# A change to a kernel

A Trainium2 kernel in raw Bass. Each change is traced through the code before it is run; then its result is given, and at the end why.

## The inputs

From the reference program:

~~~python
D_MODEL = 1024
BATCH = 1
SEQ = 1024
DEPTH = 2
N_MIXERS = 2
EXPAND = 2
D_INNER = EXPAND * D_MODEL
POOL_WINDOWS = (2, 4, 8, 16)
N_POOL_GROUPS = len(POOL_WINDOWS)
POOL_GROUP_DIM = D_INNER // N_POOL_GROUPS
SB_HEADS = 16
SB_QK_DIM = 64
SB_V_DIM = D_INNER // SB_HEADS
SB_QK_WIDTH = SB_HEADS * SB_QK_DIM
Q_BLOCK = 128
RMS_EPS = 1e-6
N_POOL_LAYERS = (DEPTH + 1) // 2
N_SB_LAYERS = DEPTH // 2
DEPTH_2 = 1
CHUNK = 64
N_MIXERS_2 = 3
N_LAYERS_A = len(range(0, DEPTH_2, N_MIXERS_2))
N_LAYERS_B = len(range(1, DEPTH_2, N_MIXERS_2))
N_LAYERS_C = len(range(2, DEPTH_2, N_MIXERS_2))
D_FF = 4 * D_MODEL
CONV_W = 4
GDN_DK = 128
GDN_DV = 128
GDN_HEADS = D_MODEL // GDN_DK
GDN_QK = GDN_HEADS * GDN_DK
GDN_V = GDN_HEADS * GDN_DV
GDN_CONV_CH = 2 * GDN_QK + GDN_V
GDN_IN = GDN_CONV_CH + GDN_V + 2 * GDN_HEADS
S5_GROUP = 16
S5_GROUPS = D_MODEL // S5_GROUP
S5_STATE = 64
M2_INNER = 2 * D_MODEL
M2_HEAD_DIM = 64
M2_HEADS = M2_INNER // M2_HEAD_DIM
M2_GROUPS = 8
def setup_inputs(seed=0):
    out = dict(first_inputs(seed))
    for name, value in second_inputs(seed + 1).items():
        if name != "x":
            out[name + "_2"] = value
    return out
def setup_inputs(seed=0):
    import zlib
    import numpy as np
    out = dict(_drawn_inputs(seed))
    spreads = {}
    factors = {'pool_scale': 4.441,
     'norm_mix_g_2': 3.075,
     'norm_mlp_g_2': 11.326,
     'gdn_o_norm_g_2': 17.82,
     'final_norm_g_2': 7.672}
    for name, (base, spread) in spreads.items():
        noise = np.random.default_rng([zlib.crc32(name.encode()), seed]).standard_normal(out[name].shape)
        drawn = base * np.exp(spread * noise) if base else spread * noise
        out[name] = __import__('jax').numpy.asarray(drawn.astype(out[name].dtype))
    for name, factor in factors.items():
        out[name] = (out[name] * factor).astype(out[name].dtype)
    return out
~~~

## The kernel

This version passes the check below. Parts that the changes do not touch are left out, as marked.

~~~python
import concourse.bass as bass
from concourse import mybir
from concourse.alu_op_type import AluOpType as ALU
from contextlib import ExitStack, contextmanager
import numpy as np
F32, F32R = mybir.dt.float32, mybir.dt.float32r
ACT = mybir.ActivationFunctionType
P = 128
S, D, DI = 1024, 1024, 2048
HALF = 512
KC, TT = D // P, S // P
GROUPS, WINDOWS = 4, (2, 4, 8, 16)
PAD = max(WINDOWS)
# ... lines 14 to 17 left out
    def add(self, k=1):
        self.n += k
        return self.value()
    def value(self, ahead=0):
        v = self.base + self.n + ahead
        assert v > 0 or self.turn is None
        return v if self.turn is None else self.turn * self.per + v
# ... lines 25 to 42 left out
def build(nc, t, out):
    ctx = ExitStack()
    with ctx:
        at = [16640]
        def place(name, shape, dt=F32, offset=None):
            size = int(np.prod(shape[1:])) * 4
            if offset is None:
                offset = at[0]
                at[0] += (size + 31) // 32 * 32
            assert offset + size <= 229344, (name, offset + size)
            return nc.alloc_sbuf_tensor_at(name, shape, dt, offset=offset)
        def sem(name):
            return ctx.enter_context(nc.semaphore(name))
        raw = [place(f"weights_raw_{s}", [P, KC * P]) for s in range(2)]
# ... lines 57 to 63 stand in the diff
        A_hi = place("state_a_hi", [P, KC, S], F32R)
        A_lo = place("state_a_lo", [P, KC, S], F32R)
        free0 = at[0]
# ... lines 67 to 98 left out
        hacc_o = place("stream_again", [P, KC, S])
# ... lines 100 to 102 left out
        out_nat = nc.alloc_sbuf_tensor_at("out_natural", [P, TT, D], F32, offset=free0 + KC * S * 4)
        KB = 1024
        a0, b0, tail0 = A_hi.manual_sbuf_range[0], free0 + KC * S * 4, free0 + 3 * KC * S * 4
        BLOCKS = ("b11", "b21", "b22", "t3", "t1", "t2", "t4")
        PRODUCTS = ("b11", "t2", "t3", "t1", "b21", "t4", "b22")
# ... lines 108 to 115 left out
        first_stage = nc.alloc_sbuf_tensor_at("relu_blocks_staged", [P, 3, 2, HALF], F32R, offset=a0 + 16 * KB)
        second_stage = nc.alloc_sbuf_tensor_at("relu_sums_staged", [P, 4, 2, HALF], F32R, offset=a0 + 32 * KB)
        first_stage_f, second_stage_f = (x[:, :, :, :].bitcast(F32) for x in (first_stage, second_stage))
        r_first = nc.alloc_sbuf_tensor_at("relu_first", [P, S], F32, offset=a0 + 28 * KB)
        down_hi = [nc.alloc_sbuf_tensor_at(f"down_weights_hi_{s}", [P, HALF], F32R, offset=a0 + (48 + 2 * s) * KB) for s in range(3)]
        down_lo_w = [nc.alloc_sbuf_tensor_at(f"down_weights_lo_{s}", [P, HALF], F32R, offset=a0 + (54 + 2 * s) * KB) for s in range(3)]
        WH = [x[:, :] for x in down_hi] + [x[:, c:c + HALF] for x in w_hi for c in (0, HALF)]
        WL = [x[:, :] for x in down_lo_w] + [x[:, c:c + HALF] for x in w_lo for c in (0, HALF)]
        row_sum = [nc.alloc_sbuf_tensor_at(f"down_weights_row_sum_{s}", [P, HALF], F32, offset=a0 + (60 + 2 * s) * KB) for s in range(2)]
# ... lines 125 to 133 stand in the diff
        x_sum = nc.alloc_sbuf_tensor_at("x_square_sum", [P, TT], F32, offset=pool_lo.manual_sbuf_range[0] + 3 * D * 4)
        pool_sum, pool_square = pool_hi.manual_sbuf_range[0] + 2 * S * 4, pool_lo.manual_sbuf_range[0] + 2 * S * 4
        pool_sum = nc.alloc_sbuf_tensor_at("pool_square_sum", [P, S], F32, offset=pool_sum)
        pool_square = [nc.alloc_sbuf_tensor_at(f"pool_square_{s}", [P, S], F32, offset=pool_square + s * S * 4) for s in range(2)]
# ... lines 138 to 145 left out
        vn, kd, Dm, QD, NT, X, XT, oT = (place(n, [P, TT, P]) for n in
# ... lines 147 to 172 left out
        psum = ctx.enter_context(nc.psum_tensor("banks", [P, 8, HALF], F32))
# ... lines 174 to 194 left out
        PRE = {n: i + 1 for i, n in enumerate(["ones", "zeros", "eps", "ab0", "ab1", "ax", "cl", "sp", "decay", "g", "G", "Gn", "bn", "gl", "dl", "neg"])}
        PRA = {n: i + 1 for i, n in enumerate(["alog", "exp", "ln", "beta", "kdec", "cd", "eg"])}
# ... lines 197 to 201 left out
        pool_chunk, pool_squared, pool_summed, pool_mean = sem("pool_chunk_final"), sem("pool_squared"), sem("pool_summed"), sem("pool_mean")
        mix_chunk, mix_squared, mix_summed, mix_mean = sem("mix_chunk_final"), sem("mix_squared"), sem("mix_summed"), sem("mix_mean")
# ... lines 204 to 211 stand in the diff
        p_pe, p_dve, p_act, p_pool = sem("prep_products"), sem("prep_vector"), sem("prep_scalar"), sem("prep_masked")
        row_landed, silu_in, silu_done, conv_step = sem("row_landed"), sem("silu_in"), sem("silu_done"), sem("conv_step")
# ... lines 214 to 220 left out
        down_done, down_copied, down_taken, down_added = sem("down_products"), sem("first_product_copied"), sem("down_products_taken"), sem("shared_sum_added")
# ... lines 222 to 232 left out
        class Events:
# ... lines 234 to 245 left out
            def did(self, name, ins):
                kind = 0 if (self.mine, 0) in EVENTS and name in EVENTS[self.mine, 0][1] else 1
                s, names = EVENTS[self.mine, kind]
                assert names[self.next[kind] % len(names)] == name, (name, names[self.next[kind] % len(names)])
                self.next[kind] += 1
                ins.then_inc(s, 1)
        HOPS = 34
        MEAN_BANK = 1
        DOWN = [(j, x) for x in PRODUCTS for j in (0, 1)] + [(j, x) for j in (2, 3) for x in PRODUCTS]
        DOWN_AT = {y: q for q, y in enumerate(DOWN)}
        TAKEN_AT = {y: n for n, y in enumerate(y for y in DOWN if y[1] != "b11")}
        SUMS_AT = {y: n for n, y in enumerate((j, s) for j, x in DOWN for s in {"b11": ("s1", "s3", "s2"), "b21": ("s4",)}.get(x, ()))}
# ... lines 258 to 265 stand in the diff
            lower, upper = slice(0, HALF), slice(HALF, 2 * HALF)
            return {"b11": first[:, lower], "t2": first[:, lower], "t3": second[:, lower], "t1": row_sum[j % 2][:, :],
                    "b21": first[:, upper], "t4": second[:, upper], "b22": first[:, upper]}[x]
# ... lines 269 to 278 left out
        EARLY = {10: (0,), 11: (1,)}
        def step_of(n):
# ... lines 281 to 287 stand in the diff
        w_in0, w_out0 = rows(t["pool_w_in"]), rows(t["pool_w_out"])
        w_grp = t["pool_w"].rearrange("a g (k p) n -> p (a g k) n", p=P)
# ... lines 290 to 295 left out
        def _(sp):
            def load_x(j):
                sp.dma_start(x_in[:, 2 * j:2 * j + 2, :], x_nat[:, 2 * j:2 * j + 2, :]).then_inc(x_landed[j], 16)
            def vec(dst, src, landed=consts_landed):
                sp.dma_start(dst, src, allow_slow_non_contiguous=True).then_inc(landed, 16)
# ... lines 301 to 311 left out
            def vec2(dst, src):
                sp.dma_start(dst, src, allow_slow_non_contiguous=True).then_inc(c_consts, 16)
# ... lines 314 to 334 left out
            vec(gains[:, 0, :], t["norm_g"][0].rearrange("(k p) -> p k", p=P), gain_landed)
# ... lines 336 to 339 left out
            load_x(3)
            vec(gains[:, 1, :], t["norm_g"][1].rearrange("(k p) -> p k", p=P))
# ... lines 342 to 348 stand in the diff
                load_pair(g + 1, 0)
            load_group(GROUPS - 1, True)
# ... lines 351 to 512 left out
            def store_blocks(n):
                for w, (ready, part, staged) in enumerate(((2, slice(0, 3), first_stage_f), (4, slice(3, 7), second_stage_f))):
                    sp.wait_ge(relu_lo, 4 * n + ready)
                    sp.dma_start(r_dram[part, :, n, :, :].rearrange("i p w n -> p i w n"), staged).then_inc(relu_stored[w], 16)
# ... lines 517 to 520 left out
            def load_block(g, x):
                for w, part in enumerate(block_parts(x)):
                    sp.dma_start(part.bitcast(F32), r_dram[BLOCKS.index(x), :, 4 * g:4 * g + 4, w, :]).then_inc(block_landed[x], 16)
# ... lines 524 to 546 left out
            load_block(0, "b21")
            store_blocks(15)
            for w, x in enumerate(("t4", "b22")):
                sp.wait_ge(relu_stored[w], 16 * 16)
                load_block(0, x)
            for g in range(4):
                for j, last in ((2, 0), (3, 1)):
                    sp.wait_ge(down_split_lo, N_DOWN * g + DOWN_AT[last, "b22"] + 1)
                    load_down(g, j)
                if g < 3:
                    for j, last in ((0, 2), (1, 3)):
                        sp.wait_ge(down_split_lo, N_DOWN * g + DOWN_AT[last, "b22"] + 1)
                        load_down(g + 1, j)
# ... lines 560 to 567 stand in the diff
        N_CONSTS = 11 + GROUPS * (PAD + 1)
        @block.gpsimd
        def _(pool):
            pool.memset(ident[:, :], 0.0).then_inc(consts_made, 1)
            pool.memset(mean_of[:, :], 1.0 / D).then_inc(consts_made, 1)
            pool.memset(eps_col[:, 0:1], EPS).then_inc(consts_made, 1)
            pool.memset(eps_col[:, 1:2], EPS * EPS).then_inc(consts_made, 1)
            pool.memset(eps_col[:, 2:3], 0.0).then_inc(consts_made, 1)
            pool.wait_ge(consts_made, 5)
            pool.affine_select(out=ident[:, :], in_=ident[:, :], compare_op=ALU.not_equal, fill=1.0, base=0,
# ... lines 578 to 602 left out
            def sum_squares(chunk, squared, summed, total, square):
                pool.wait_ge(chunk, 1)
                pool.memset(total[:, :], 0.0).then_inc(summed, 1)
                for c in range(KC - 1):
                    pool.wait_ge(squared, c + 1)
                    pool.wait_ge(summed, c + 1)
                    pool.tensor_tensor(total[:, :], total[:, :], square[c % len(square)][:, :], ALU.add).then_inc(summed, 1)
            for c in range(TT):
                pool.wait_ge(x_squared, c + 1)
                pool.tensor_tensor(x_diag[:, c, :], ident[:, :], x_sum[:, c:c + 1].to_broadcast([P, P]), ALU.mult).then_inc(x_diagonal, 1)
# ... lines 613 to 624 left out
            def weigh(n):
# ... lines 626 to 628 left out
                ins = pool.tensor_tensor(b, b, left[c][:, HALF - w + 1:HALF + 1], ALU.mult)
                if k == 1:
# ... lines 631 to 633 left out
                    ins = pool.tensor_copy(left[c][:, HALF:HALF + 1], left[c][:, HALF - w:HALF - w + 1])
                if k == 2:
# ... lines 636 to 638 left out
                    ins = pool.memset(left[c][:, HALF:HALF + 1], 1.0)
# ... lines 640 to 698 left out
            def invert_blocks():
# ... lines 700 to 702 left out
                for j in range(1, BLK - 1):
# ... lines 704 to 707 left out
                    pool.tensor_tensor(t, Xb[:, j + 1:, j:j + 1].to_broadcast([TT * P // BLK, below, j]),
                                       Xb[:, j:j + 1, 0:j].to_broadcast([TT * P // BLK, below, j]), ALU.mult).then_inc(block_step, 1)
# ... lines 710 to 735 left out
                ev.head = e
                head()
# ... lines 738 to 744 stand in the diff
            st_lo, sq, nd = Tally(), Tally(), Tally()
            ph, yh = Tally(), Tally()
            def gemm(kc, cols, rhs, ready=None):
# ... lines 748 to 750 left out
                for m in range(cols):
                    for h in range(2):
                        bank = half.fixed % 4
# ... lines 754 to 776 left out
            def first_part(slot, h, k):
                bank, at = 2 * slot + h, k * P
# ... lines 779 to 813 left out
            def pool_out_by_halves(rhs):
# ... lines 815 to 817 left out
                for r in range(2):
                    for m in range(2):
                        for h in range(2):
                            bank = (base + 2 * m + h) % 4
# ... lines 822 to 848 left out
            def gemm_part(part_tile, h, k0, k1, rhs, end=KC):
                slot, bank = part_tile % 2, half.fixed % 2
# ... lines 851 to 1049 left out
            def out2_tile(between):
# ... lines 1051 to 1053 left out
                for first, end in ((0, OUT_K), (OUT_K, KC)):
                    for h in range(2):
                        bank = (half.fixed + h) % 4
# ... lines 1057 to 1194 left out
            for h in range(2):
                for w in range(2):
                    slot, bank = (tile.fixed + w) % 2, half.fixed % 4
# ... lines 1198 to 1200 left out
                    for k in range(KC):
                        hi, lo = Bs(k, slice(h * HALF, h * HALF + HALF))
                        whi, wlo = w_hi[slot][:, k * P:k * P + P], w_lo[slot][:, k * P:k * P + P]
                        pe.matmul(psum[:, bank, :], whi, hi, start=(k == 0), stop=False)
                        pe.matmul(psum[:, bank, :], whi, lo, start=False, stop=False)
# ... lines 1206 to 1251 stand in the diff
                copied.add(4)
            down("first")
# ... lines 1254 to 1266 stand in the diff
            sdone, nd, npe = Tally(), Tally(), Tally()
            gi, pi, yi = Tally(), Tally(), Tally()
            def split_weights(done):
# ... lines 1270 to 1274 left out
                act.activation(w_hi[slot][:, :], raw[slot][:, :], ACT.Copy).then_inc(weights_hi, 1)
            def root(dst, mean, which):
                act.activation(dst, mean, ACT.Ln, bias=eps_col[:, which:which + 1]).then_inc(norm_act, 1)
                act.wait_ge(norm_act, nd.add())
                act.activation(dst, dst, ACT.Exp, scale=-0.5).then_inc(norm_act, 1)
# ... lines 1280 to 1284 left out
            for n in range(2 * KC):
                k, hs = n % KC, slice(n // KC * HALF, n // KC * HALF + HALF)
                act.wait_ge(x_copied, n + 1)
                act.activation(A_hi[:, k, hs], hacc[:, k, hs], ACT.Copy, scale=gains[:, 0, k:k + 1]).then_inc(state_hi, 1)
                if n % 2:
# ... lines 1290 to 1293 left out
                    act.activation(x_square[c % 2][:, :], x_in[:, c, :], ACT.Square, accum_out=x_sum[:, c:c + 1]).then_inc(x_squared, 1)
# ... lines 1295 to 1297 left out
            act.wait_ge(consts_landed, 16 * N_CONST_DMA)
            def group(last, first=False):
                for step in range(14):
# ... lines 1301 to 1308 left out
                    if step < 8 and step % 2 == 0:
                        act.wait_ge(pooled_in, pi.add())
                        act.activation(pool_hi[:, step // 2, :], win[0][:, PAD:], ACT.Copy).then_inc(pooled_hi_done, 1)
# ... lines 1312 to 1314 left out
                    elif step == 8 or step == 9:
                        for c in range(2):
# ... lines 1317 to 1319 left out
                            act.activation((yA_hi, pool_hi)[step - 8][:, c, :], gated[:, 2 * (step - 8) + c, :], ACT.Copy).then_inc(y_hi_done, 1)
                    if last and step == 9:
                        act.preload_act_table_set(LN_EXP)
                    for c in range(2 * (step - 10), 2 * (step - 10) + 2) if last and step >= 10 else ():
                        act.wait_ge(pool_chunk, c + 1)
                        act.activation(A_hi[:, c, :], hacc[:, c, :], ACT.Copy, scale=gains[:, 1, c:c + 1]).then_inc(state_hi, 1)
# ... lines 1326 to 1415 left out
            for c in range(KC):
# ... lines 1417 to 1420 left out
                for w in range(2):
                    if c >= 2:
                        act.wait_ge(mid_summed, 2 * c - 3 + w)
                    act.activation((squares_o if c else y_stage)[w][:, :], hacc_o[:, c, :], ACT.Square,
                                   scale=gains[:, 2, c:c + 1] if w else 1.0).then_inc(mid_squared, 1)
# ... lines 1426 to 1465 left out
            def norm_roots(which):
                squares = (qn, k_next)["qk".index(which)]
                for h in range(2):
                    ev.wait("pe", f"{which}_sum{h}")
                    ev.did(f"{which}_ln{h}", act.activation(squares[:, 4 * h:4 * h + 4, :].rearrange("p c n -> p (c n)"), psum[:, 7, :], ACT.Ln,
                                                            bias=eps_col[:, 0:1], scale=float(D)))
# ... lines 1472 to 1543 left out
            act.activation(kdec_s[:, :, :], kdec_s[:, :, :], ACT.Exp).then_inc(pre_act, 1)
            act.activation(cd_s[:, :, :], glast[:, :, :], ACT.Exp).then_inc(pre_act, 1)
            act.activation(eg_s[:, :, :], Gn[:, :, :], ACT.Exp).then_inc(pre_act, 1)
# ... lines 1547 to 1567 left out
            def next_state(i):
                c = CHUNK_ORDER[i]
                act.wait_ge(mix_chunk, i + 1)
                act.activation(B_hi[:, c, :], hacc_o[:, c, :], ACT.Copy, scale=gains[:, 4, c:c + 1]).then_inc(state_hi, 1)
                act.wait_ge(mix_summed, i + 1)
                act.activation(mix_square[:, :], hacc_o[:, c, :], ACT.Square).then_inc(mix_squared, 1)
            split_weights(halves.value())
            halves.add(8)
            for i in range(KC):
                next_state(i)
                if i in (2, 4, 5):
                    split_weights(halves.value())
# ... lines 1580 to 1587 stand in the diff
                    act.wait_ge(bank_full, halves.value(0 if b >= 5 else -1))
                if x == "b11":
                    act.wait_ge(down_landed[j % 2], came[j % 2].value(64 * over + 32 * (j // 2 + 1)))
                elif x == "t2":
                    act.wait_ge(down_sums, sums.value(N_SUMS * over + SUMS_AT[j, "s2"] + 1))
                elif x == "b22":
                    act.wait_ge(down_sums, sums.value(N_SUMS * over + SUMS_AT[j, "s4"] + 1))
                act.activation(WH[b % 7], down_source(j, x), ACT.Copy).then_inc(down_split_hi, 1)
# ... lines 1596 to 1598 left out
            root(inv[:, :], two_banks(4), 0)
            def up_pair(last=False):
# ... lines 1601 to 1604 left out
                if last:
                    halves.add(2)
                    for b in range(6):
                        down_weights_hi(b, True)
                act.wait_ge(relu_in, ri.add(2))
                act.activation(first_stage[:, 0, 0, :], r_first[:, 0:HALF], ACT.Copy).then_inc(relu_hi, 1)
                act.activation(first_stage[:, 1:3, 0, :], first_stage_f[:, 1:3, 1, :], ACT.Copy).then_inc(relu_hi, 1)
                for part in (0, 2):
                    act.wait_ge(relu_sums, rs.add(2))
                    act.activation(second_stage[:, part:part + 2, 0, :], second_stage_f[:, part:part + 2, 1, :], ACT.Copy).then_inc(relu_hi, 1)
            for n in range(4):
                up_pair()
            with turns(act, 2, [(tile, 8), (landed[0], 64), (landed[1], 64), (halves, 16), (ri, 8), (rs, 16)]):
                for n in range(4):
# ... lines 1619 to 1656 stand in the diff
            tile, half = Tally(), Tally()
            sth, npe, nact = Tally(), Tally(), Tally()
            gs, phd, yhd = Tally(), Tally(), Tally()
            def chain(ins):
                ins.then_inc(dve_step, 1)
# ... lines 1662 to 1666 left out
            def take():
                bank = half.fixed % 4
# ... lines 1669 to 1697 left out
            dve.wait_ge(consts_landed, 16 * N_CONST_DMA)
# ... lines 1699 to 1704 left out
            def group(g, last, first=False):
                for s in range(14):
                    if s >= 8 or s % 2 == 0:
                        split_weights()
                    if s < 8 and s % 2 == 0:
                        for h in range(2):
# ... lines 1711 to 1713 left out
                            ins = dve.tensor_tensor(xb[:, PAD + h * HALF:PAD + h * HALF + HALF], src, inv[:, h * HALF:h * HALF + HALF], ALU.mult)
# ... lines 1715 to 1717 left out
                        for d in range(4):
                            dst = win[d % 2]
# ... lines 1720 to 1727 left out
                        ins = dve.scalar_tensor_tensor(out=win[0][:, PAD:], in0=win[1][:, PAD:], scalar=win_inv[:, bass.ds(g, 1)],
# ... lines 1729 to 1734 left out
                    elif s < 8:
                        for h in range(2):
                            src = take()
                            ins = dve.tensor_tensor(gated[:, s // 2, h * HALF:h * HALF + HALF], src, inv[:, h * HALF:h * HALF + HALF], ALU.mult)
# ... lines 1739 to 1741 left out
                    elif s < 10:
                        if s == 8:
                            dve.wait_ge(gate_silu, gs.add(4))
                        for m in range(2):
                            c = 2 * (s - 8) + m
                            for h in range(2):
                                src = take()
                                dst = gated[:, c, h * HALF:h * HALF + HALF]
                                ins = dve.scalar_tensor_tensor(out=dst, in0=src, scalar=pscale[:, bass.ds(g * 4 + c, 1)], in1=dst, op0=ALU.mult, op1=ALU.mult)
# ... lines 1751 to 1753 left out
                    else:
                        for c in (2 * (s - 10), 2 * (s - 10) + 1):
                            for h in range(2):
                                src = take()
                                dst = hacc[:, c, h * HALF:h * HALF + HALF]
# ... lines 1759 to 1793 left out
            def take2():
                bank = half.fixed % 2
# ... lines 1796 to 1893 left out
            with turns(dve, 4, [(tile, 2), (half, 4), (ysh, 2), (back[0], 16), (back[1], 16)]) as i:
                for m in range(2):
# ... lines 1896 to 1900 left out
                    for h in range(2):
                        src = take()
                        dst = hacc_o[:, bass.ds(2 * i + m, 1), h * HALF:h * HALF + HALF].rearrange("p a n -> p (a n)")
                        dve.tensor_tensor(dst, dst, src, ALU.add).then_inc(bank_free, 1)
            for c in range(KC):
                split_weights()
                for h in range(2):
                    src = take()
                    dst = hacc_o[:, c, h * HALF:h * HALF + HALF]
# ... lines 1910 to 1952 left out
            did("sp", dve.tensor_tensor(sp8[:, :], sp8[:, :], gT8[:, :], ALU.max))
# ... lines 1954 to 1962 left out
            def tap(dst, i, which, done=conv_done):
# ... lines 1964 to 1967 left out
                else:
                    dve.wait_ge(conv_step, cst.value())
                    ins = dve.scalar_tensor_tensor(out=dst[:, :], in0=xc[:, i:i + S], scalar=w, in1=dst[:, :], op0=ALU.mult, op1=ALU.add)
# ... lines 1971 to 2030 left out
            def add_to(hacc, m, h, src):
                dst = hacc[:, m, h * HALF:h * HALF + HALF]
# ... lines 2033 to 2179 left out
            for i in range(5, KC):
# ... lines 2181 to 2183 left out
                dve.wait_ge(stream_back[c % 2], back[c % 2].add(16))
                take_chunk(i)
# ... lines 2186 to 2193 stand in the diff
                first, second = down_raw[j % 2]
                if x == "b11":
                    dve.tensor_tensor(row_sum[j % 2][:, :], second[:, 0:HALF], second[:, HALF:2 * HALF], ALU.add).then_inc(down_sums, 1)
                    dve.wait_ge(down_sums, sums.value(N_SUMS * over + SUMS_AT[j, "s1"] + 1))
                    dve.tensor_tensor(second[:, 0:HALF], first[:, 0:HALF], second[:, 0:HALF], ALU.subtract).then_inc(down_sums, 1)
                    dve.wait_ge(down_split_lo, rounded.value(b + 1))
                    dve.wait_ge(down_sums, sums.value(N_SUMS * over + SUMS_AT[j, "s3"] + 1))
                    dve.tensor_tensor(first[:, 0:HALF], row_sum[j % 2][:, :], first[:, 0:HALF], ALU.subtract).then_inc(down_sums, 1)
                elif x == "b21":
                    dve.wait_ge(down_split_lo, rounded.value(b + 1))
                    dve.tensor_tensor(first[:, HALF:2 * HALF], first[:, HALF:2 * HALF], first[:, 0:HALF], ALU.subtract).then_inc(down_sums, 1)
            split_weights()
            dve.wait_ge(norm_act, nact.add(2))
            def evict(w, h):
                src = take()
                hs = slice(h * HALF, h * HALF + HALF)
                dve.tensor_tensor(first_stage_f[:, 1 + h, 1, :] if w else r_first[:, hs], src, inv[:, hs], ALU.mult).then_inc(bank_free, 1)
# ... lines 2211 to 2214 left out
            def up_pair(first=False, last=False):
# ... lines 2216 to 2242 left out
                t3, t1, t2, t4 = (second_stage_f[:, s, 1, :] for s in range(4))
                if not first:
                    dve.wait_ge(relu_stored[1], rst.value())
                dve.tensor_tensor(t1, r12, r11, ALU.subtract).then_inc(relu_sums, 1)
                dve.tensor_tensor(t3, r22, r12, ALU.subtract).then_inc(relu_sums, 1)
                dve.wait_ge(relu_sums, rs.value(1))
                dve.tensor_tensor(t2, r22, t1, ALU.subtract).then_inc(relu_sums, 1)
                dve.wait_ge(relu_sums, rs.value(3))
                dve.tensor_tensor(t4, r21, t2, ALU.subtract).then_inc(relu_sums, 1)
                dve.wait_ge(relu_sums, rs.add(4))
                if last:
                    down_weights_lo(5)
# ... lines 2255 to 2258 left out
                for stage, stage_f, part in ((first_stage, first_stage_f, 1), (second_stage, second_stage_f, 0), (second_stage, second_stage_f, 2)):
                    dve.wait_ge(relu_hi, rh.add())
                    dve.tensor_tensor(stage[:, part:part + 2, 1, :], stage_f[:, part:part + 2, 1, :], stage_f[:, part:part + 2, 0, :], ALU.subtract).then_inc(relu_lo, 1)
# ... lines 2262 to 2264 left out
            with turns(dve, 2, [(tile, 8), (half, 16), (rin, 8), (rh, 16), (rs, 16), (rst, 64)]):
                for n in range(4):
# ... lines 2267 to 2284 stand in the diff
                    dve.tensor_tensor(u, v, bank, ALU.add).then_inc(down_taken, 1)
                    dve.wait_ge(down_taken, mine)
                    for c in (c12, c21):
                        dve.tensor_tensor(c, c, u, ALU.add).then_inc(down_added, 1)
                elif x == "t3":
                    dve.tensor_tensor(v, u, bank, ALU.add).then_inc(down_taken, 1)
# ... lines 2291 to 2326 stand in the diff
        'gdn_w_out_2', 'final_norm_g_2']
_OUTS = [((1, 1024, 1024), 'float32')]
# ... lines 2329 to 2344 left out
~~~

## The check

Each version is built for the chip and then run in the instruction-level simulator with its race detector on. The run must end, and the outputs must be finite and agree with the reference within bounds. A version can fail by a data race, a semaphore race, a deadlock, NaN or inf, wrong values, a read of memory that it has not written, or a refusal by the build. The simulator fills memory that was never written with NaN and refuses most reads of bytes that still belong to an earlier tile.

## Change 1, to the kernel above

~~~diff
--- before.py
+++ after.py
@@ -57,7 +57,7 @@
         w_hi = [place(f"weights_hi_{s}", [P, KC * P], F32R) for s in range(2)]
         w_lo = [place(f"weights_lo_{s}", [P, KC * P], F32R) for s in range(2)]
         inv = place("inv_rms", [P, S])
-        gains = place("norm_gains", [P, 6, KC])
+        gains = place("norm_gains", [P, 5, KC])
         ident = place("identity", [P, P])
         mean_of = place("mean_matrix", [P, P])
         eps_col = place("eps_column", [P, 3])
@@ -125,9 +125,11 @@
         down_raw = [[nc.alloc_sbuf_tensor_at(f"down_weights_raw_{s}", [P, KC * P], F32, offset=tail0 + 4 * s * KB) for s in range(2)], raw]
         first_product = [nc.alloc_sbuf_tensor_at(f"first_product_{s}", [P, HALF], F32, offset=tail0 + (8 + 4 * s) * KB) for s in range(2)]
         shared_sum = [nc.alloc_sbuf_tensor_at(f"shared_sum_{s}", [P, HALF], F32, offset=tail0 + (10 + 4 * s) * KB) for s in range(2)]
-        last_square = nc.alloc_sbuf_tensor_at("last_square", [P, S], F32, offset=tail0 + 12 * KB)
-        last_sum = nc.alloc_sbuf_tensor_at("last_square_sum", [P, S], F32, offset=inv.manual_sbuf_range[0])
-        inv_col = nc.alloc_sbuf_tensor_at("inv_rms_by_token", [P, TT], F32, offset=tail0 + 16 * KB)
+        last_square = nc.alloc_sbuf_tensor_at("last_square", [P, 4, P], F32, offset=tail0 + 12 * KB)
+        last_gain = nc.alloc_sbuf_tensor_at("last_gain_row", [P, KC, P], F32, offset=inv.manual_sbuf_range[0])
+        row_squares = nc.alloc_sbuf_tensor_at("row_squares_by_chunk", [P, TT, KC], F32, offset=tail0 + 16 * KB)
+        row_square = nc.alloc_sbuf_tensor_at("row_squares", [P, TT], F32, offset=tail0 + 16 * KB + 256)
+        inv_col = nc.alloc_sbuf_tensor_at("inv_rms_by_token", [P, TT], F32, offset=tail0 + 16 * KB + 288)
         mix_sum, mix_square = squares_o
         x_square = [nc.alloc_sbuf_tensor_at(f"x_square_{s}", [P, D], F32, offset=pool_lo.manual_sbuf_range[0] + s * D * 4) for s in range(2)]
         x_diag = nc.alloc_sbuf_tensor_at("x_square_sum_diagonal", [P, TT, P], F32, offset=pool_lo.manual_sbuf_range[0] + 2 * D * 4)
@@ -204,8 +206,8 @@
         mid_chunk, mid_squared, mid_summed, mid_mean, mid_means_joined = (sem(n) for n in
             ("mid_chunk_final", "mid_squared", "mid_summed", "mid_mean", "mid_means_joined"))
         conv_in_zeroed = sem("conv_in_zeroed")
-        last_chunk, last_squared, last_summed, last_mean = sem("last_chunk_final"), sem("last_squared"), sem("last_summed"), sem("last_mean")
-        last_scaled, last_turned, last_copied, last_root = sem("last_gained"), sem("last_turned"), sem("last_copied"), sem("last_root")
+        last_squared, last_summed, last_gain_landed = sem("last_squared"), sem("last_squares_summed"), sem("last_gain_landed")
+        last_turned, last_copied, last_root = sem("last_turned"), sem("last_copied"), sem("last_root")
         out_by_dve, out_by_act = sem("out_scaled_by_vector"), sem("out_scaled_by_scalar")
         blocks_saved, blocks_back, inverse_saved, x_blocks = sem("blocks_saved"), sem("blocks_back"), sem("inverse_saved"), sem("x_blocks")
         block_step, row_asked = sem("block_step"), sem("row_asked")
@@ -258,8 +260,18 @@
         DOWN_BANK = {"b11": 0, "b21": 0, "t2": 1, "t3": 2, "t4": 2, "t1": 3, "b22": 3}
         PAIR_IN_BANKS = {0: 3, 1: 1, 2: 0, 3: 2}
         LEAD, N_DOWN, N_TAKEN, N_SUMS = 6, len(DOWN), len(TAKEN_AT), len(SUMS_AT)
-        LAST_ORDER = (0, 4, 1, 5, 2, 6, 7, 3)
-        def down_bank(j, x):
+        DOWN_LAST = DOWN[:14] + [(j, x) for j in (2, 3) for x in ("b11", "t2", "t3", "b21", "t4")] + [(j, x) for x in ("t1", "b22") for j in (2, 3)]
+        LAST_AT = {y: n for n, y in enumerate(y for y in DOWN_LAST if y[1] != "b11")}
+        TURNS = {14: [(0, 0)], 15: [(4, 0)], 16: [(1, 0)], 17: [(5, 0)], 18: [(0, 1)], 19: [(2, 0)], 20: [(6, 0)], 21: [(4, 1)],
+                 22: [(1, 1), (5, 1)], 23: [(3, 0)], 24: [(7, 0)], 25: [(6, 1)], 26: [(7, 1)], 27: [(2, 1)], 28: [(3, 1)]}
+        TURN_AT = {y: n for n, y in enumerate(y for q in sorted(TURNS) for y in TURNS[q])}
+        def last_product(c, h):
+            return c % 4, (("b21", "b22"), ("t4", "t1"))[c // 4][h]
+        def down_list(kind):
+            return (DOWN_LAST, LAST_AT) if kind == "last" else (DOWN, TAKEN_AT)
+        def down_bank(j, x, kind="mid"):
+            if kind == "last" and j == 3 and x in ("t1", "b22"):
+                return DOWN_BANK["b11"]
             return 4 * (j == 1) + DOWN_BANK[x]
         def down_source(j, x):
             first, second = down_raw[j % 2]
@@ -281,7 +293,7 @@
             k, c = n % NS // 4, n % 4
             return k, c, HALF if k == 2 else c * P + P, (0, 1, 1)[k], (0, 1, 0)[k]
         H2 = SB_HEADS // 2 - 1
-        N_CONST_DMA = 6
+        N_CONST_DMA = 5
         x_nat = t["x"].rearrange("b (t p) d -> p (b t) d", p=P)
         def rows(w):
             return w.rearrange("a (k p) n -> p (a k) n", p=P)
@@ -342,7 +354,6 @@
             vec(gains[:, 2, :], t["norm_f"].rearrange("(k p) -> p k", p=P))
             vec(gains[:, 3, :], t["norm_mix_g_2"][0].rearrange("(k p) -> p k", p=P))
             vec(gains[:, 4, :], t["norm_mlp_g_2"][0].rearrange("(k p) -> p k", p=P))
-            vec(gains[:, 5, :], t["final_norm_g_2"].rearrange("(k p) -> p k", p=P))
             vec(pscale[:, :], t["pool_scale"][0].rearrange("(k p) -> p k", p=P))
             with turns(sp, GROUPS - 1, [(tile, 14)]) as g:
                 load_group(g)
@@ -560,8 +571,10 @@
                     for x in PRODUCTS:
                         sp.wait_ge(down_done, N_DOWN * g + DOWN_AT[3, x] + 1)
                         load_block(g + 1, x)
-            for by, n, c in ((out_by_dve, 1, 0), (out_by_act, 1, 5), (out_by_dve, 2, 1), (out_by_dve, 3, 2), (out_by_act, 2, 6),
-                             (out_by_dve, 4, 3), (out_by_act, 3, 7), (out_by_dve, 5, 4)):
+                if g == 0:
+                    sp.dma_start(last_gain[:, :, :].rearrange("p k n -> p (k n)"), t["final_norm_g_2"].partition_broadcast(P)).then_inc(last_gain_landed, 16)
+            for by, n, c in ((out_by_dve, 1, 0), (out_by_dve, 2, 1), (out_by_dve, 3, 2), (out_by_dve, 4, 3),
+                             (out_by_dve, 5, 4), (out_by_act, 1, 7), (out_by_dve, 6, 5), (out_by_dve, 7, 6)):
                 sp.wait_ge(by, n)
                 sp.dma_start(out_rows[:, c, :], out_nat[:, c, :]).then_inc(out_stored, 16)
             sp.wait_ge(out_stored, 16 * TT)
@@ -738,7 +751,6 @@
             ev.head = HEADS - 2
             head()
             sum_squares(mix_chunk, mix_squared, mix_summed, mix_sum, [mix_square])
-            sum_squares(last_chunk, last_squared, last_summed, last_sum, [last_square])
         @block.tensor
         def _(pe):
             tile, half = Tally(), Tally()
@@ -1206,46 +1218,60 @@
                         last = pe.matmul(psum[:, bank, :], wlo, hi, start=False, stop=(k == KC - 1))
                     last.then_inc(bank_full, 1)
             tile.add(2)
-            def turn_chunk(i):
-                c = LAST_ORDER[i]
-                pe.wait_ge(last_scaled, i + 1)
-                if i >= 2:
-                    pe.wait_ge(last_copied, i - 1)
-                for t in range(TT):
-                    last = pe.transpose(psum[:, 4 + 2 * (i % 2) + t // 4, (t % 4) * P:(t % 4) * P + P], hacc_o[:, c, t * P:t * P + P], ident[:, :])
+            def turn_half(c, h):
+                e = TURN_AT[c, h]
+                pe.wait_ge(down_taken, taken.value(LAST_AT[last_product(c, h)] + 1))
+                if e == 0:
+                    pe.wait_ge(down_taken, taken.value(LAST_AT[1, "b22"] + 1))
+                if e >= 4:
+                    pe.wait_ge(last_copied, e - 3)
+                    pe.wait_ge(last_squared, e - 3)
+                for t in range(4):
+                    last = pe.transpose(psum[:, 4 + e % 4, t * P:t * P + P], hacc_o[:, c, (4 * h + t) * P:(4 * h + t + 1) * P], ident[:, :])
                 last.then_inc(last_turned, 1)
             split, landed, taken, copied = Tally(), Tally(), Tally(), Tally()
             def down(kind):
-                turn_at = {16: 0, 17: 1, 20: 2, 21: 3, 24: 4, 25: 5} if kind == "last" else {}
-                for q, (j, x) in enumerate(DOWN):
+                products, taken_at = down_list(kind)
+                for q, (j, x) in enumerate(products):
                     before = PAIR_IN_BANKS[j]
                     def wait_taken(pair, product):
-                        pe.wait_ge(down_taken, taken.value(TAKEN_AT[pair, product] + 1 - N_TAKEN * (pair == before and j < 2)))
+                        if pair == before and j < 2:
+                            pe.wait_ge(down_taken, taken.value(TAKEN_AT[pair, product] + 1 - N_TAKEN))
+                        else:
+                            pe.wait_ge(down_taken, taken.value(taken_at[pair, product] + 1))
                     pe.wait_ge(down_split_lo, split.value(q + 1))
                     if j == 0:
                         pe.wait_ge(block_landed[x], landed.value(32))
                     if kind == "first" and j == 0 and x in ("b11", "t2", "t3", "t1"):
                         pe.wait_ge(bank_free, half.value(1 + (DOWN_BANK[x] - half.fixed) % 4))
                     elif x in ("b11", "t3", "t1"):
-                        if kind != "first" or j != 1:
+                        if kind == "last" and (j, x) == (3, "t1"):
+                            wait_taken(3, "b21")
+                        elif kind == "last" and (j, x) == (2, "t1"):
+                            wait_taken(0, "b22")
+                        elif kind != "first" or j != 1:
                             wait_taken(before, {"b11": "b21", "t3": "t4", "t1": "b22"}[x])
                     elif x == "b21":
                         pe.wait_ge(down_copied, copied.value(j + 1))
                     elif x in ("t4", "b22"):
-                        pe.wait_ge(down_taken, taken.value(TAKEN_AT[j, {"t4": "t3", "b22": "t1"}[x]] + 1))
-                    bank, onto = down_bank(j, x), x in ("b21", "t4", "b22")
+                        pe.wait_ge(down_taken, taken.value(taken_at[j, {"t4": "t3", "b22": "t1"}[x]] + 1))
+                    bank, onto = down_bank(j, x, kind), x in ("b21", "t4", "b22")
                     blk_hi, blk_lo = block_parts(x)
                     for k in range(4):
+                        if kind == "last" and q == N_DOWN - 1 and k == 2:
+                            for y in TURNS[q]:
+                                turn_half(*y)
                         whi, wlo = WH[q % 7][:, k * P:k * P + P], WL[q % 7][:, k * P:k * P + P]
                         hi, lo = blk_hi[:, k, :], blk_lo[:, k, :]
                         pe.matmul(psum[:, bank, :], whi, hi, start=(k == 0 and not onto), stop=False, skip_group_check=True)
                         pe.matmul(psum[:, bank, :], whi, lo, start=False, stop=False, skip_group_check=True)
                         last = pe.matmul(psum[:, bank, :], wlo, hi, start=False, stop=(k == 3), skip_group_check=True)
                     last.then_inc(down_done, 1)
-                    if q in turn_at:
-                        if turn_at[q] == 1:
-                            pe.wait_ge(down_taken, taken.value(TAKEN_AT[1, "b22"] + 1))
-                        turn_chunk(turn_at[q])
+                    for y in TURNS.get(q, ()) if kind == "last" and q < N_DOWN - 1 else ():
+                        turn_half(*y)
+                if kind == "last":
+                    for y in TURNS[N_DOWN]:
+                        turn_half(*y)
                 split.add(N_DOWN)
                 landed.add(32)
                 taken.add(N_TAKEN)
@@ -1254,13 +1280,6 @@
             with turns(pe, 2, [(split, N_DOWN), (landed, 32), (taken, N_TAKEN), (copied, 4)]):
                 down("mid")
             down("last")
-            turn_chunk(6)
-            for part, x in enumerate((last_sum, last_square)):
-                pe.wait_ge(*((last_squared, KC) if part else (last_summed, KC)))
-                for c in range(TT):
-                    last = pe.matmul(psum[:, MEAN_BANK, c:c + 1], x[:, c * P:c * P + P], mean_of[:, 0:1], start=(part == c == 0), stop=(part == 1), skip_group_check=True)
-            last.then_inc(last_mean, 1)
-            turn_chunk(7)
         @block.scalar
         def _(act):
             tile, landed, halves = Tally(), [Tally(), Tally()], Tally()
@@ -1580,8 +1599,8 @@
                     halves.add(2)
             ri, rs = Tally(), Tally()
             prod, sums, came = Tally(), Tally(), [Tally(), Tally()]
-            def down_weights_hi(b, first=False):
-                over, (j, x) = b // N_DOWN, DOWN[b % N_DOWN]
+            def down_weights_hi(b, first=False, products=DOWN):
+                over, (j, x) = b // N_DOWN, products[b % N_DOWN]
                 if not first or b >= 7:
                     act.wait_ge(down_done, prod.value(b - 6))
                 elif b >= 3:
@@ -1619,38 +1638,50 @@
                     up_pair()
             for n in range(4):
                 up_pair(last=(n == 3))
-            def last_chunk_scaled(i):
-                c = LAST_ORDER[i]
-                act.wait_ge(last_chunk, i + 1)
-                act.wait_ge(last_summed, i + 1)
-                act.activation(last_square[:, :], hacc_o[:, c, :], ACT.Square).then_inc(last_squared, 1)
-                act.activation(hacc_o[:, c, :], hacc_o[:, c, :], ACT.Copy, scale=gains[:, 5, c:c + 1]).then_inc(last_scaled, 1)
+            def square_half(c, h):
+                e = TURN_AT[c, h]
+                act.wait_ge(last_turned, e + 1)
+                if e:
+                    act.wait_ge(last_squared, e)
+                bank = psum[:, 4 + e % 4, :]
+                if (c, h) == (3, 1):
+                    act.activation(last_square[:, :, :].rearrange("p t n -> p (t n)"), bank, ACT.Square).then_inc(last_squared, 1)
+                    return
+                for t in range(4):
+                    ins = act.activation(last_square[:, t, :], bank[:, t * P:t * P + P], ACT.Square, accum_out=row_squares[:, 4 * h + t, c:c + 1])
+                ins.then_inc(last_squared, 1)
+            def last_norm(h):
+                ts = slice(4 * h, 4 * h + 4)
+                act.wait_ge(last_summed, 1 + 2 * h)
+                act.activation(inv_col[:, ts], row_square[:, ts], ACT.Ln, bias=eps_col[:, 0:1], scale=1.0 / D).then_inc(last_root, 1)
+                act.wait_ge(last_root, 2 * h + 1)
+                act.activation(inv_col[:, ts], inv_col[:, ts], ACT.Exp, scale=-0.5).then_inc(last_root, 1)
             def down(kind):
-                scale_at = {13: 0, 14: 1, 15: 2, 16: 3, 21: 4, 22: 5} if kind == "last" else {}
-                for q, (j, x) in enumerate(DOWN):
+                products = down_list(kind)[0]
+                for q, (j, x) in enumerate(products):
                     if x == "b11":
                         act.wait_ge(down_done, prod.value(q + 1))
                         act.activation(first_product[j == 1][:, :], psum[:, down_bank(j, x), :], ACT.Copy).then_inc(down_copied, 1)
                     if kind != "last" or q + LEAD < N_DOWN:
-                        down_weights_hi(q + LEAD, kind == "first")
-                    if q in scale_at:
-                        last_chunk_scaled(scale_at[q])
+                        down_weights_hi(q + LEAD, kind == "first", products)
+                    if kind == "last" and q == 26:
+                        last_norm(0)
+                    for y in TURNS.get(q - 1, ()) if kind == "last" else ():
+                        square_half(*y)
                 for tally, per in ((prod, N_DOWN), (sums, N_SUMS), (came[0], 64), (came[1], 64)):
                     tally.add(per)
             down("first")
             with turns(act, 2, [(prod, N_DOWN), (sums, N_SUMS), (came[0], 64), (came[1], 64)]):
                 down("mid")
             down("last")
-            last_chunk_scaled(6)
-            last_chunk_scaled(7)
-            act.wait_ge(last_mean, 1)
-            act.activation(inv_col[:, :], psum[:, MEAN_BANK, 0:TT], ACT.Ln, bias=eps_col[:, 0:1]).then_inc(last_root, 1)
-            act.wait_ge(last_root, 1)
-            act.activation(inv_col[:, :], inv_col[:, :], ACT.Exp, scale=-0.5).then_inc(last_root, 1)
-            act.wait_ge(last_root, 2)
-            act.wait_ge(last_copied, KC)
-            for t in range(5, TT):
-                act.activation(out_nat[:, t, :].rearrange("p (k n) -> p k n", k=KC), hacc_o[:, :, t * P:t * P + P], ACT.Copy, scale=inv_col[:, t:t + 1]).then_inc(out_by_act, 1)
+            for q in (27, 28):
+                for y in TURNS[q]:
+                    square_half(*y)
+            last_norm(1)
+            act.wait_ge(last_root, 4)
+            act.wait_ge(last_copied, 16)
+            t = TT - 1
+            act.activation(out_nat[:, t, :].rearrange("p (k n) -> p k n", k=KC), hacc_o[:, :, t * P:t * P + P], ACT.Copy, scale=inv_col[:, t:t + 1]).then_inc(out_by_act, 1)
         @block.vector
         def _(dve):
             step = Tally()
@@ -2186,8 +2217,8 @@
                 next_rest(i)
             rin, rh, rs, rst = Tally(), Tally(), Tally(), Tally()
             prod, rounded, sums, copied, taken, added = Tally(), Tally(), Tally(), Tally(), Tally(), Tally()
-            def down_weights_lo(b):
-                over, (j, x) = b // N_DOWN, DOWN[b % N_DOWN]
+            def down_weights_lo(b, products=DOWN):
+                over, (j, x) = b // N_DOWN, products[b % N_DOWN]
                 src = down_source(j, x)
                 dve.wait_ge(down_split_hi, rounded.value(b + 1))
                 dve.tensor_tensor(WL[b % 7], src, WH[b % 7].bitcast(F32), ALU.subtract).then_inc(down_split_lo, 1)
@@ -2267,18 +2298,34 @@
                     up_pair()
             for n in range(4):
                 up_pair(last=(n == 3))
-            def copy_turned(i):
-                c, b = LAST_ORDER[i], 4 + 2 * (i % 2)
-                dve.wait_ge(last_turned, i + 1)
-                dve.tensor_copy(hacc_o[:, c, :], psum[:, b:b + 2, :].rearrange("p b n -> p (b n)")).then_inc(last_copied, 1)
-            def take_product(q):
-                j, x = DOWN[q]
+            def copy_turned(c, h):
+                e = TURN_AT[c, h]
+                dve.wait_ge(last_turned, e + 1)
+                dst = hacc_o[:, c, h * HALF:h * HALF + HALF].rearrange("p (t n) -> p t n", n=P)
+                dve.tensor_tensor(dst, psum[:, 4 + e % 4, :].rearrange("p (t n) -> p t n", n=P), last_gain[:, c:c + 1, :].to_broadcast([P, 4, P]), ALU.mult).then_inc(last_copied, 1)
+            def sum_rows(h):
+                ts = slice(4 * h, 4 * h + 4)
+                if h:
+                    dve.wait_ge(last_squared, 16)
+                    dve.tensor_reduce(row_squares[:, ts, 3:4], last_square[:, :, :], mybir.AxisListType.X, ALU.add).then_inc(last_summed, 1)
+                    dve.wait_ge(last_summed, 2)
+                else:
+                    dve.wait_ge(last_squared, TURN_AT[7, 0] + 1)
+                dve.tensor_reduce(row_square[:, ts], row_squares[:, ts, :], mybir.AxisListType.X, ALU.add).then_inc(last_summed, 1)
+            def scale_out(t):
+                if t % 4 == 0:
+                    dve.wait_ge(last_root, 2 + 2 * (t // 4))
+                    dve.wait_ge(last_copied, 16 if t else TURN_AT[7, 0] + 1)
+                dve.tensor_scalar(out_nat[:, t, :].rearrange("p (k n) -> p k n", k=KC), hacc_o[:, :, t * P:t * P + P], inv_col[:, t:t + 1], None, ALU.mult).then_inc(out_by_dve, 1)
+            def take_product(q, kind):
+                products, taken_at = down_list(kind)
+                j, x = products[q]
                 if x == "b11":
                     return
-                s, bank = int(j == 1), psum[:, down_bank(j, x), :]
+                s, bank = int(j == 1), psum[:, down_bank(j, x, kind), :]
                 c11, c12, c21, c22 = (hacc_o[:, j + 4 * m, h * HALF:h * HALF + HALF] for m in range(2) for h in range(2))
                 u, v = shared_sum[s][:, :], first_product[s][:, :]
-                mine = taken.value(TAKEN_AT[j, x] + 1)
+                mine = taken.value(taken_at[j, x] + 1)
                 dve.wait_ge(down_done, prod.value(q + 1))
                 if x == "t2":
                     dve.wait_ge(down_copied, copied.value(j + 1))
@@ -2291,36 +2338,41 @@
                     dve.wait_ge(down_taken, mine)
                     dve.tensor_tensor(c22, c22, v, ALU.add).then_inc(down_added, 1)
                 else:
-                    if x == "t1":
+                    if x in ("t1", "t4"):
                         dve.wait_ge(down_added, added.value(3 * ADDED_AT[j]))
                     c = {"t1": c22, "b21": c11, "t4": c21, "b22": c12}[x]
                     dve.tensor_tensor(c, c, bank, ALU.add).then_inc(down_taken, 1)
             ADDED_AT = {0: 2, 1: 2, 2: 3, 3: 4}
             def down(kind):
-                final_at = {12: (0, "b22", 2), 13: (1, "b22", 2), 20: (2, "b22", 2), 26: (3, "t4", 1), 27: (3, "b22", 1)} if kind == "last" else {}
-                copy_at = {17: 0, 18: 1, 21: 2, 22: 3, 25: 4, 26: 5} if kind == "last" else {}
                 for q in range(N_DOWN):
-                    take_product(q)
-                    if q in final_at:
-                        j, x, n = final_at[q]
-                        dve.wait_ge(down_taken, taken.value(TAKEN_AT[j, x] + 1))
-                        dve.sem_inc(last_chunk, n)
+                    if kind == "last" and q == N_DOWN - 1:
+                        for y in TURNS[q]:
+                            copy_turned(*y)
+                    take_product(q, kind)
                     if kind != "last" or q + LEAD < N_DOWN:
-                        down_weights_lo(q + LEAD)
-                    if q in copy_at:
-                        copy_turned(copy_at[q])
+                        down_weights_lo(q + LEAD, down_list(kind)[0])
+                    if kind == "last" and q == 26:
+                        scale_out(2)
+                    for y in TURNS.get(q, ()) if kind == "last" and q < N_DOWN - 1 else ():
+                        copy_turned(*y)
+                    if kind == "last" and q == 24:
+                        sum_rows(0)
+                    if kind == "last" and q == 25:
+                        scale_out(0)
+                        scale_out(1)
+                    if kind == "last" and q == 26:
+                        scale_out(3)
                 for tally, per in ((prod, N_DOWN), (rounded, N_DOWN), (sums, N_SUMS), (copied, 4), (taken, N_TAKEN), (added, 12)):
                     tally.add(per)
             down("first")
             with turns(dve, 2, [(prod, N_DOWN), (rounded, N_DOWN), (sums, N_SUMS), (copied, 4), (taken, N_TAKEN), (added, 12)]):
                 down("mid")
             down("last")
-            copy_turned(6)
-            copy_turned(KC - 1)
-            dve.wait_ge(last_copied, KC)
-            dve.wait_ge(last_root, 2)
-            for t in range(5):
-                dve.tensor_scalar(out_nat[:, t, :].rearrange("p (k n) -> p k n", k=KC), hacc_o[:, :, t * P:t * P + P], inv_col[:, t:t + 1], None, ALU.mult).then_inc(out_by_dve, 1)
+            copy_turned(3, 1)
+            sum_rows(1)
+            dve.wait_ge(last_copied, 16)
+            for t in range(4, TT - 1):
+                scale_out(t)
     return nc
 _INS = ['x', 'norm_g', 'pool_w_in', 'pool_w', 'pool_scale', 'pool_w_out', 'sb_w_in', 'sb_w_out', 'norm_f', 'norm_mix_g_2',
         'norm_mlp_g_2', 'mlp_w1_2', 'mlp_w2_2', 'gdn_w_in_2', 'gdn_conv_w_2', 'gdn_a_log_2', 'gdn_dt_bias_2', 'gdn_o_norm_g_2',
~~~

### Trace

1. The diff, hunk by hunk.
- `gains` loses its sixth row, and `final_norm_g_2` leaves it. `N_CONST_DMA` goes from 6 to 5.
- `last_square` shrinks to [P, 4, P] at tail0+12 KB. `last_gain` [P, 8, 128] lies over `inv`. `row_squares`, `row_square` and `inv_col` lie at tail0+16 KB, +256 and +288.
- Semaphores: `last_chunk`, `last_mean` and `last_scaled` go, and `last_gain_landed` arrives.
- Tables: `DOWN_LAST`, `LAST_AT`, `TURNS`, `TURN_AT`, `last_product`, and a `down_bank` with a kind.
- SP: one vector load removed, the gain DMA added at g == 0, and a new store order.
- GpSimd: the last `sum_squares` is removed.
- PE: `turn_half`, a new product order for the last group, and no mean matmuls.
- ACT: `square_half`, `last_norm`, and one output chunk.
- DVE: `copy_turned` with a gain, `sum_rows`, `scale_out`, and a kind in `take_product`.

2. Layout. `last_square` takes 4*128*4 = 2048 bytes, 12 to 14 KB past tail0, the bytes of `first_product_1`. `row_squares` is 8*8*4 = 256 bytes, so `row_square` at +256 and `inv_col` at +288 (32 bytes each) abut without overlap. Does a j=1 product still use `first_product_1` when squares begin? Turn 0 waits for taken (1, "b22"). Before it on DVE, (1, "t1") waited for `down_added` 3*2 = 6, which includes the add reading `v`. ACT squares only after `last_turned` 1. The overlap is ordered.

3. Constants. The removed `vec(gains[:, 5, :]...)` signalled `consts_landed`, and the count drops by one to match.

4. Order of the last group. Positions 0 to 13 are unchanged. 14 to 18 are j=2 with b11, t2, t3, b21, t4. 19 to 23 are the same for j=3. 24 is (2,t1), 25 (3,t1), 26 (2,b22), 27 (3,b22). `SUMS_AT` still comes from `DOWN`: the sums are emitted at b11 and b21, whose order 2,2,3,3 is the same in both lists, so its counts hold. j=2 and j=3 use different `down_raw[j % 2]` and `row_sum[j % 2]`, so the delayed t1 and b22 sources survive. Prefetches past position 27 happen only under first and mid with `DOWN`.

5. Product banks. (2,t1) goes to bank 3 and waits for (0,b22). (3,t1) goes to bank 0 and waits for (3,b21), then (3,b22) accumulates there after (3,t1) is taken. (3,b11) in bank 0 waits for (2,b21); (3,t3) in bank 2 waits for (2,t4). For j=0 and 1, `TAKEN_AT` minus `N_TAKEN` refers to the preceding mid group, which used `DOWN`. No bank is reused early.

6. Added sums. With t4 now ahead of t1, could t4 update c21 before its t2 add? `if x in ("t1", "t4")` waits for 9 at j=2 and 12 at j=3, exactly the adds emitted by positions 18 and 23. The c22 and c12 updates come later still. For `first_product[0]`, ACT's write at position 19 follows the taking of (2,b21), which sits behind the `v` add in the VectorE queue. The Trainium skill's PSUM page calls that queue strict FIFO, and the b21 increment belongs to a later engine instruction.

7. Turns. There are 16: e=0 is (0,0), e=5 is (2,0), e=11 is (7,0), e=15 is (3,1). Banks are 4+e%4. At e=4, PE waits for copied 1 and squared 1, so both readers of bank 4 are done. At e=15 it waits for 12 and 12, so bank 7 from e=11 is free. ACT and DVE both read one turn bank: can those reads coincide? `square_half` and `copy_turned` each wait for the same `last_turned` e+1, and no line orders ACT's read against DVE's. The Trainium skill's PSUM page says ScalarE-read with VectorE-read on the same bank and quadrant raises a collision. For e=0, ACT squares bank 4 after its position-15 weight work, while DVE copies it after its position-14 work; neither waits for `last_copied` or `last_squared` of that turn. This is an unordered same-bank access on the chip, though whether the check flags two reads is not shown.

8. Progress. At position 24 `sum_rows(0)` waits for `last_squared` 12, which ACT supplies at its position 25 from PE's turn 11. ACT's `last_norm(0)` at 26 waits for `last_summed` 1, then raises `last_root` to 2, which releases `scale_out(0)` at DVE position 25. In product 27, PE does turn 14 at k == 2 after (2,b22) is taken; DVE copies it before taking 27. Turn 15 then waits for (3,b22). The tail sums raise `last_summed` to 3, `last_norm(1)` raises the root to 4, and copied reaches 16. No cycle appears.

9. Arithmetic. All h=0 turns have e ≤ 11, so `row_squares[:, 0:4, :]` is full at 12. Column 3 of h=1 comes from the DVE reduction over `last_square`, followed by the wait for 2. The squares use ungained PSUM values, scaled by 1/D with eps. The gain multiplies channel c*128+n, matching the row layout. Values would be correct if the gain is present.

10. The new buffer `last_gain`. Writer: SP's `sp.dma_start(last_gain...).then_inc(last_gain_landed, 16)`. Is its start safe against `inv`? SP has waited for all of group 0's `down_done`, after the up pairs' evictions, so that side is ordered. Reader: `copy_turned`, whose waits are `dve.wait_ge(last_turned, e + 1)` and nothing more. Which line waits for `last_gain_landed`? The name is new and appears only in its `sem(...)` declaration and in SP's increment. PE's `turn_half` waits for taken, copied and squared; ACT waits for none of it; SP itself never waits for it before going on.

11. Could another signal cover it? The DMA is issued after group 1's block loads, and PE waits for those `block_landed` counts. The Trainium skill's DMA page says nothing orders DMAs across the engines and that only the full completion count shows the data has landed. Later `load_block` completions are not this DMA's own count; whether they cover it all the same is not settled here. Two groups of elapsed time are not an order either. The first read, turn 0 in the last group, follows no wait for the DMA's own semaphore.

12. Output stores. DVE counts 1 to 7 map to chunks 0 to 6 and ACT's 1 to chunk 7, matching `scale_out` order 0,1,2,3,4,5,6.

13. Weighing. No line waits for `last_gain_landed` between the DMA write of `last_gain` and the VectorE read. The two-reader bank overlap points to the same class. By timing the values would probably be right, but the detector needs an order. A data race on `last_gain` is forecast.

Verdict before the run: it fails with a data race (chance of passing: 4 in 100).

### Result

The version failed with a data race.

~~~text
PsumBankConflict: PSUM bank conflict (core 0): DVE READ(banks) and the earlier Activation READ(banks) both use PSUM bank 4, partitions 0-31, and nothing orders them: the earlier instruction is Activation instruction #1400 and engine DVE is only synchronized with Activation instructions through #1395.
Prior Instruction I-11629 : ACT Activation out=[dt.float32@last_square_138_set+384:[[512, 128], [1, 128]], dt.float32@row_squares_by_chunk_140_set+24:[[64, 128], [1, 1]]] in=[dt.float32@banks_set+2432:[[4096, 128], [1, 128]], 0, 1, 0] func=ActivationFunctionType.Square  update:S[last_squared]++1
Current Instruction I-15386 : DVE TensorTensor wait:S[last_turned]>=1 out=[dt.float32@stream_again_110_set:[[8192, 128], [1, 512]]] in=[dt.float32@banks_set+2048:[[4096, 128], [1, 512]], dt.float32@last_gain_row_139_set:[[1024, 128], [0, 4], [1, 128]]] op=AluOpType.mult  update:S[last_copied]++1
~~~

## Trying a fix

Step 7 found this: VectorE's turn-0 copy I-15386 and ScalarE's square I-11629 (#1400) both read bank 4, and VectorE is synchronized only through #1395. `copy_turned` must wait for that turn's `last_squared`. Steps 10 and 11 name a wait that no line makes, on `last_gain_landed`.

~~~diff
--- before.py
+++ after.py
@@ -2301,5 +2301,8 @@
             def copy_turned(c, h):
                 e = TURN_AT[c, h]
+                if e == 0:
+                    dve.wait_ge(last_gain_landed, 16)
                 dve.wait_ge(last_turned, e + 1)
+                dve.wait_ge(last_squared, e + 1)
                 dst = hacc_o[:, c, h * HALF:h * HALF + HALF].rearrange("p (t n) -> p t n", n=P)
                 dve.tensor_tensor(dst, psum[:, 4 + e % 4, :].rearrange("p (t n) -> p t n", n=P), last_gain[:, c:c + 1, :].to_broadcast([P, 4, P]), ALU.mult).then_inc(last_copied, 1)
~~~

Every turn's copy now follows the four squares, or the one whole-bank square, and turn 0 follows the gain DMA. The risk is a cycle: at position 18 ScalarE first waits for product 19, which needs only (2,b21) taken at 17. `last_norm(0)` needs the sum from position 24, before the wait at 25. Both progress. A fault hidden so far, such as one around `out_nat` and the unprinted block placements, is the remaining doubt. Chance of passing: 84 in 100.

The patched version passed the check.

The run confirms that the check passes with both waits; the patched version was not run on a chip. The bank wait cures the reported fault: a turn's copy no longer overlaps its squares, and it also waits for what ScalarE has queued before them. The gain wait was not tested alone. The forecast's "needs only (2,b21) taken at 17" is false: product 19 also waits for `down_split_lo`, and turn 4, queued before it, for `last_copied` 1 and `last_squared` 1.

## Why change 1 failed

The rule is on the PSUM page that step 7 uses: two engines on one bank and quadrant need an order, reads against reads included. It measured ScalarE-read with VectorE-read raising a collision on 20 of 20 executes, so a chip would be harmed whenever these reads overlap. This kernel on a chip: not run.

Before the change, `last_chunk_scaled` squared `hacc_o` in SBUF, so `copy_turned` was the only reader of a turned chunk in PSUM.

The trace in hindsight. The verdict was right in its class, but its leading cause was not the reported one. Step 7 found the exact pair, bank 4 at e=0, and left open "whether the check flags two reads"; the message settles that it does.

Step 13 forecast the race on `last_gain`, and the run did not report that one: the reported conflict is on `banks`, between ACT and DVE reads.

What steps 10 and 11 say of the print holds: in the failing version no line waits for `last_gain_landed`. The failing run did not report a race on `last_gain`, and the patched version adds that wait together with the one for the bank.

To carry over. When a change gives a PSUM bank a second reader on another engine in the same quadrant, check that something orders one read after the other, since both waiting on the producer's semaphore leaves read against read unordered.
